# A change to a kernel

A Trainium2 kernel in raw Bass. Each change is traced through the code before it is run; then its result is given, and at the end why.

## The inputs

From the reference program:

~~~python
D_MODEL = 1024
BATCH = 1
SEQ = 256
DEPTH = 2
GRID_W = 64
CTX_LEN = 256
ATT_HEADS = 8
ATT_KV_HEADS = 2
ATT_HEAD_DIM = 64
ATT_GROUP = ATT_HEADS // ATT_KV_HEADS
WINDOW = 128
ATT_BLOCK = 128
ATT_SPAN = ATT_BLOCK + 2 * WINDOW
ROPE_THETA = 10000.0
ML_HEADS = 4
ML_QK_DIM = 64
ML_V_DIM = 128
ML_CHUNK = 64
ML_CONV = 5
GATE_CAP = 15.0
ATT_WIDTH = ATT_HEADS * ATT_HEAD_DIM
ATT_KV_WIDTH = ATT_KV_HEADS * ATT_HEAD_DIM
ML_QK_WIDTH = ML_HEADS * ML_QK_DIM
ML_WIDTH = ML_HEADS * ML_V_DIM
ML_GATES = 4 * ML_HEADS
MIX_WIDTH = ATT_WIDTH + ML_WIDTH
SPLIT_SIZES = (ATT_WIDTH, ATT_KV_WIDTH, ATT_KV_WIDTH, ML_QK_WIDTH, ML_QK_WIDTH, ML_WIDTH, ML_WIDTH, ML_GATES)
IN_WIDTH = ATT_WIDTH + 2 * ATT_KV_WIDTH + 2 * ML_QK_WIDTH + 2 * ML_WIDTH + ML_GATES
FFN_DIM = 2816
N_EXPERTS = 8
TOP_K = 2
EPS = 1e-6
HEAD_DIM = 64
N_MIX_HEADS = D_MODEL // HEAD_DIM
CONV_WIDTH = D_MODEL // 4
CONV_GROUPS = CONV_WIDTH // HEAD_DIM
RET_HEADS = (N_MIX_HEADS - CONV_GROUPS) // 2
def setup_inputs(seed=0):
    out = dict(first_inputs(seed))
    for name, value in second_inputs(seed + 1).items():
        if name != "x":
            out[name + "_2"] = value
    return out
def setup_inputs(seed=0):
    import zlib
    import numpy as np
    out = dict(_drawn_inputs(seed))
    spreads = {}
    factors = {'norm1_g': 3.488,
     'norm2_g': 3.143,
     'conv_b': 7.092,
     'attn_sink': 8.0,
     'g_att': 5.706,
     'g_ml': 7.583,
     'b_router': 8.0,
     'rel_bias_2': 5.198}
    for name, (base, spread) in spreads.items():
        noise = np.random.default_rng([zlib.crc32(name.encode()), seed]).standard_normal(out[name].shape)
        drawn = base * np.exp(spread * noise) if base else spread * noise
        out[name] = jnp.asarray(drawn.astype(out[name].dtype))
    for name, factor in factors.items():
        out[name] = (out[name] * factor).astype(out[name].dtype)
    return out
~~~

## The kernel

This version passes the check below. Parts that the changes do not touch are left out, as marked.

~~~python
import math
import numpy as np
import concourse.bass as bass
from concourse import mybir
from contextlib import ExitStack
F32 = mybir.dt.float32
F32R = mybir.dt.float32r
UNITS = 3
UNIT = 1024
BF16 = mybir.dt.bfloat16
ALU = mybir.AluOpType
ACT = mybir.ActivationFunctionType
AX = mybir.AxisListType
RING = 4
SLOT = 2048
FF = 2816
NF = FF // 128
NEG = -1.0e30
EPS = 1e-6
LN_EPS = 1e-5
ALPHA = (2.0 * 2) ** 0.25
def param_layout():
# ... lines 23 to 29 left out
    at, out = 0, {}
# ... lines 31 to 34 left out
def const_layout():
    names = [("I", 128), ("M1024", 128), ("M512", 128), ("M128", 128), ("M64", 128), ("R1", 128),
             ("SW", 128), ("R2", 128), ("cos1", 256), ("sin1", 256), ("cos2", 256), ("sin2", 256),
             ("sel", 16), ("eh", 512), ("den", 16), ("mf", 128), ("mb", 128), ("dec", 1536),
             ("oh", 384), ("cm", 256), ("pref", 8), ("tri", 128), ("one", 128), ("iota", 256)]
    at, out = 0, {}
    for n, w in names:
        out[n] = (at, w)
        at += w
    return out, at
def constants():
    lay, n = const_layout()
    C = np.zeros((128, n), np.float32)
    def put(name, a):
        o, w = lay[name]
        C[:a.shape[0], o:o + w] = a.reshape(a.shape[0], w)
# ... lines 51 to 56 left out
    def rot(half):
        R = np.zeros((128, 128))
        for m in range(128):
            if m % (2 * half) < half:
                R[m + half, m] = -1
            else:
                R[m - half, m] = 1
        return R
# ... lines 65 to 119 left out
    B = np.zeros((128, 384), np.float32)
# ... lines 121 to 124 left out
class Op:
    def __init__(self, fn, after, sem=None, val=0):
        self.fn, self.sem, self.val = fn, sem, val
        self.after = []
        self.marked = False
        self.case = None
        self.dma = sem is not None
        self.wait(*after)
    def wait(self, *after):
        for a in after:
            if isinstance(a, (list, tuple)):
                self.wait(*a)
            elif a is not None:
                a.marked = True
                self.after.append(a)
class Queue:
    def __init__(self, sem):
        self.sem, self.ops, self.pending = sem, [], []
    def do(self, fn, *after, case=None):
        op = Op(fn, after)
        op.case = case
        op.queue = id(self)
        op.wait(*self.pending)
        self.pending = []
        self.ops.append(op)
        return op
    def dma(self, fn, sem, val, *after):
        op = Op(fn, after, sem, val)
        op.wait(*self.pending)
        self.pending = []
        self.ops.append(op)
        return op
    def number(self):
        n = 0
        for op in self.ops:
            if op.marked and not op.dma:
                n += 1
                op.sem, op.val = self.sem, n
    def emit(self, e, wide_test=None):
        seen = {}
        at = 0
        while at < len(self.ops):
            case = self.ops[at].case
            end = at
            while end < len(self.ops) and self.ops[end].case == case:
                end += 1
            run = self.ops[at:end]
            at = end
            if case is None:
                self.emit_run(e, run, seen)
# ... lines 175 to 178 left out
            with e.Else():
                self.emit_run(e, run, seen, False)
    def emit_run(self, e, run, seen, *form):
        for op in run:
            need = {}
            for a in op.after:
                k = id(a.sem)
                if a.val > need.get(k, (None, 0))[1]:
                    need[k] = (a.sem, a.val)
            for k, (s, v) in need.items():
                if seen.get(k, 0) < v:
                    seen[k] = v
                    e.wait_ge(s, v)
            ins = op.fn(e, *form)
            if op.dma:
                ins.then_inc(op.sem, 16)
            elif op.marked:
                ins.then_inc(op.sem, 1)
def last_of_each(ops):
    last = {}
    for op in ops:
        last[op.queue] = op
    return list(last.values())
class Slot:
    def __init__(self, n):
        self.n, self.used, self.load, self.last = n, 0, None, []
class Seg:
    def __init__(self, slot, off, w):
        self.slot, self.off, self.w = slot, off, w
class Program:
    pass
def record():
    return []
def build(nc, np_cols, nc_cols, finish_plan):
    ctx = ExitStack()
    plan = []
    stream = []
    with ctx:
        def sb(name, cols, dt=F32):
            return ctx.enter_context(nc.sbuf_tensor(name, [128, cols], dt))
        def sem(name):
            return ctx.enter_context(nc.semaphore(name))
        PE, DV, AC, GP, SP = (Queue(sem(f"s_{x}")) for x in ("pe", "dve", "act", "pool", "sp"))
        s_ring = [sem(f"s_ring{i}") for i in range(RING)]
        s_load = [sem(f"s_load{i}") for i in range(6)]
        s_bias = [sem(f"s_bias{i}") for i in range(3)]
        s_out = sem("s_out")
        x_in = nc.dram_tensor("in_x", [128, 8 * 512], F32, kind="ExternalInput").ap()
        p_in = nc.dram_tensor("in_p", [128, np_cols], F32, kind="ExternalInput").ap()
        c_in = nc.dram_tensor("in_c", [128, nc_cols], F32, kind="ExternalInput").ap()
        r_in = nc.dram_tensor("in_r", [2, 1024], F32, kind="ExternalInput").ap()
        b_in = nc.dram_tensor("in_b", [128, 384], F32, kind="ExternalInput").ap()
        out_d = nc.dram_tensor("out_y", [128, 8 * 256], F32, kind="ExternalOutput").ap()
        scratch = nc.dram_tensor("bias_scratch", [6, 128, 384], F32, kind="Internal").ap()
        ring = sb("ring", RING * SLOT)
        PR = sb("params", np_cols)
        CS = sb("consts", nc_cols)
        CB = sb("constb", 384, BF16)
        XT = sb("XT", 8 * 512)
        HT = sb("HT", 8 * 512)
        BIAS = sb("BIAS", 6 * 256)
        MOD = sb("MOD", 192)
        MS = sb("MS", 64)
        small = sb("small", 256)
        CNT = sb("CNT", 8, mybir.dt.int32)
        def share(*tensors):
            with ExitStack() as part:
                return [part.enter_context(nc.sbuf_tensor(n_, [128, w_], d_)) for n_, w_, d_ in tensors]
        CROW, JUNK, arena = share(("CROW", 2048, F32), ("JUNK", 2048, BF16), ("arena", 18800, F32))
        banks = [ctx.enter_context(nc.psum_tensor(f"bank{i}", [128, 512], F32)) for i in range(8)]
        players, _ = param_layout()
        clay, _ = const_layout()
        def par(name, i=0, w=1, rows=128):
            o = players[name][0] + i
            return PR[0:rows, o:o + w]
        def con(name, i=0, w=None, rows=128):
            o, full = clay[name]
            w = full if w is None else w
            return CS[0:rows, o + i:o + i + w]
        def view(t, off, *dims):
            n = 1
            for d in dims:
                n *= d
            a = t[:, off:off + n]
            if len(dims) == 1:
                return a
            names = "abcd"[:len(dims)]
            return a.rearrange(f"p ({' '.join(names)}) -> p {' '.join(names)}",
                               **{names[i]: dims[i] for i in range(len(dims))})
        X = view(XT, 0, 8, 512)
        H = view(HT, 0, 8, 512)
        def seg(key, idx, r0, c0, w, parts=None):
            if not stream or stream[-1].used + w > SLOT:
                s = Slot(len(stream))
                n = s.n
                dst = ring[:, (n % RING) * SLOT:(n % RING + 1) * SLOT]
                s.load = Op(lambda e, n=n, dst=dst: e.dma_start(dst, W["w"][n]), (),
                            s_ring[n % RING], 16 * (n // RING + 1))
                stream.append(s)
            s = stream[-1]
            g = Seg(s, s.used, w)
            at = s.used
            for r_, c_, w_ in parts or [(r0, c0, w)]:
                plan.append((key, idx, r_, c_, w_, s.n, at))
                at += w_
            s.used += w
            return g
        def wap(g, c=0, w=None):
            w = g.w if w is None else w
            o = (g.slot.n % RING) * SLOT + g.off + c
            return ring[:, o:o + w]
        W = {}
        counts = {}
        free = [(b, []) for b in range(8)]
        def take():
            b, toks = free.pop(0)
            PE.pending += toks
            return b
        def give(b, *toks):
            free.append((b, list(toks)))
        def mm(out, lhsT, rhs, start, stop, *after, segs=()):
            op = PE.do(lambda e: e.matmul(out, lhsT, rhs, start=start, stop=stop,
                                          skip_group_check=True), *after)
            for g in segs:
                op.wait(g.slot.load)
                g.slot.last.append(op)
            return op
        def tr(out, in_, *after):
            return PE.do(lambda e: e.transpose(out, in_, con("I")), *after)
        def act(out, in_, func, *after, bias=0.0, scale=1.0, accum=None):
            if accum is None:
                return AC.do(lambda e: e.activation(out, in_, func, bias=bias, scale=scale), *after)
            return AC.do(lambda e: e.activation(out, in_, func, bias=bias, scale=scale, accum_out=accum),
                         *after)
        def copy(q, out, in_, *after):
            if q is AC:
                return AC.do(lambda e: e.copy(out, in_), *after)
            return q.do(lambda e: e.tensor_copy(out, in_), *after)
        def tt(out, a, b, op, *after, q=None):
            return (q or DV).do(lambda e: e.tensor_tensor(out, a, b, op), *after)
        def ts(out, a, s1, s2, op0, op1, *after, q=None):
            if s2 is None:
                return (q or DV).do(lambda e: e.tensor_scalar(out, a, s1, None, op0), *after)
            return (q or DV).do(lambda e: e.tensor_scalar(out, a, s1, s2, op0, op1), *after)
        def stt(out, a, s, b, op0, op1, *after):
            return DV.do(lambda e: e.scalar_tensor_tensor(out=out, in0=a, scalar=s, in1=b, op0=op0,
                                                          op1=op1), *after)
        def recip(out, a, *after):
            return DV.do(lambda e: e.reciprocal(out, a), *after)
        def clear(ap, *after):
            return GP.do(lambda e: e.memset(ap, 0.0), *after)
        def barrier():
            last = [q.ops[-1] for q in (PE, DV, AC, GP) if q.ops]
            for q in (PE, DV, AC, GP):
                q.pending += last
        def load(i, dst, src):
            return AC.dma(lambda e: e.dma_start(dst, src), s_load[i], 16)
        loads = [load(0, PR[:, :], p_in), load(1, CS[:, 0:1024], c_in[:, 0:1024]),
                 load(2, XT[:, :], x_in), load(3, CS[:, 1024:], c_in[:, 1024:])]
        bstage = view(arena, 0, 384)
        loads.append(load(4, bstage, b_in))
        loads.append(load(5, CROW[:, :].rearrange("p (c k) -> p c k", c=2), r_in.unsqueeze(0).to_broadcast([128, 2, 1024])))
        for q in (PE, DV, AC):
            q.pending += loads[:1]
        IB, WM0, WM1 = CB[:, 0:128], CB[:, 128:256], CB[:, 256:384]
        BI = view(BIAS, 0, 6, 256)
# ... lines 345 to 366 left out
        def MD(l):
            return view(MOD, 96 * l, 48, 2)
        def MSV(l, name):
            return view(MS, 32 * l + (0 if name == "n1g" else 16), 8, 2)
        def mod(l, m0, m1):
            b = take()
            for m in range(m0, m1):
                for k in range(8):
                    g = seg("w_mod", (l,), 128 * k, 128 * m, 128)
                    op = mm(banks[b][:, 2 * (m - m0):2 * (m - m0) + 2], wap(g), cond[:, k, :],
                            k == 0, k == 7, tc, segs=[g])
            n = m1 - m0
            o = tt(MD(l)[:, m0:m1, :], banks[b][:, 0:2 * n].rearrange("p (m c) -> p m c", c=2),
                   par(f"bmod{l}", m0, n).unsqueeze(2).to_broadcast([128, n, 2]), ALU.add, op)
            give(b, o)
            return o
        def mod_gain(l, name, chunk, *after):
            g = par(f"{name}{l}", 0, 8)
            return stt(MSV(l, name), MD(l)[:, 8 * chunk:8 * chunk + 8, :], 1.0,
                       g.unsqueeze(2).to_broadcast([128, 8, 2]), ALU.add, ALU.mult, *after)
# ... lines 387 to 391 left out
        def pump(n=1):
            for _ in range(n):
                if not mod_todo:
                    return
                l, m = mod_todo.pop(0)
                g = seg("w_mod.T", (l,), 128 * m, 0, 1024)
                for c in range(2):
                    o = DV.do(lambda e, g=g, c=c, l=l, m=m: e.tensor_tensor_reduce(
                        out=JUNK[:, 1024 * c:1024 * c + 1024], in0=wap(g), in1=crow[:, c, :], scale=1.0, scalar=0.0, op0=ALU.mult,
                        op1=ALU.add, accum_out=MD(l)[:, m, c:c + 1]), g.slot.load, trow, junk[c])
                    junk[c] = o
                g.slot.last.append(o)
                if m % 16 == 15:
                    m0 = m - 15
                    md = MD(l)[:, m0:m + 1, :]
                    o = tt(md, md, par(f"bmod{l}", m0, 16).unsqueeze(2).to_broadcast([128, 16, 2]), ALU.add, o)
                if m == 47:
                    mod_ready[l, 2] = mod_gain(l, "n2g", 4, o)
                if m == 15:
                    mod_ready[l, 1] = mod_gain(l, "n1g", 1, o)
        SQ = view(arena, 17264, 2, 512)
        RS = view(arena, 18288, 512)
        sq_free = [None, None]
        def each(after, k):
            return after[k] if isinstance(after, list) and len(after) == 8 else after
        def stats(src, nblk, n, mat, eps, after=None, rs=None):
            b = take()
            for k in range(nblk):
                s = act(SQ[:, k % 2, 0:n], src(k), ACT.Square, sq_free[k % 2], each(after, k))
                m = mm(banks[b][:, 0:n], mat, SQ[:, k % 2, 0:n], k == 0, k == nblk - 1, s)
                sq_free[k % 2] = m
            r = RS[:, 0:n] if rs is None else rs
            o = ts(r, banks[b][:, 0:n], eps, None, ALU.add, None, m)
            give(b, o)
            o = recip(r, r, o)
            return act(r, r, ACT.Sqrt, o)
        def adaln(l, name, shift, t0, after, mod_op):
# ... lines 429 to 435 left out
                for c, (u, v) in ((0, (256, 512)), (1, (0, 256))):
                    if u < t0:
                        continue
                    toks.append(act(H[:, k, u:v], H[:, k, u:v], ACT.Identity, o, mod_op,
                                    bias=md[:, 8 * shift + k, c:c + 1], scale=ms[:, k, c:c + 1]))
                out.append(toks)
            return out
        units = {}
        def new_units(UH, UL):
            units.update(hi=UH, lo=UL, n=0, free=[None] * UNITS)
        def split(g, case=None):
            u = units["n"] % UNITS
            units["n"] += 1
            hi = units["hi"][:, UNIT * u:UNIT * u + g.w]
            lo = units["lo"][:, UNIT * u:UNIT * u + g.w]
            raw, hi32 = wap(g), hi.bitcast(F32)
            a = AC.do(lambda e, *f: e.copy(hi, raw), g.slot.load, units["free"][u], case=case)
            b = DV.do(lambda e, *f: e.tensor_tensor(lo, raw, hi32, ALU.subtract), a, units["free"][u],
                      case=case)
            g.slot.last += [a, b]
            return hi, lo, u, b
        def split_rest(q, hi, lo, src, *after, case=None, form=None):
            a = AC.do(lambda e, *f: e.copy(hi, src), *after, case=case)
            b = DV.do(lambda e, *f: e.tensor_tensor(lo, src, hi.bitcast(F32), ALU.subtract), a, *after,
                      case=case)
            return b
        def gemm_split(key, idx, c0, hi, lo, n, nk=8, after=None, bank=None, col=0):
            b = take() if bank is None else bank
            dst = banks[b][:, col:col + n]
            for k0 in range(0, nk, 8):
                ks = range(k0, min(k0 + 8, nk))
                g = seg(key, idx, 0, 0, 128 * len(ks), [(128 * k, c0, 128) for k in ks])
                wh, wl, u, ready = split(g)
                for k in ks:
                    c = slice(128 * (k - k0), 128 * (k - k0) + 128)
                    mm(dst, wh[:, c], hi(k), k == 0, False, ready, after[k] if after else None)
                    mm(dst, wh[:, c], lo(k), False, False)
                    op = mm(dst, wl[:, c], hi(k), False, k == nk - 1)
                units["free"][u] = op
            return b, op
        pumping = [0]
        def gemm(key, idx, c0, rhs, n, nk=8, M=128, after=None):
            b = take()
            for k in range(nk):
                g = seg(key, idx, 128 * k, c0, M)
                op = mm(banks[b][0:M, 0:n], wap(g), rhs(k), k == 0, k == nk - 1,
                        after[k] if after else None, segs=[g])
            pump(pumping[0])
            return b, op
        def gemm_tok(key, idx, c0, w, lhs, toks, after=None):
            gs = [seg(key, idx, 128 * k, c0, w) for k in range(8)]
            for tb in toks:
                b = take()
                for k in range(8):
                    op = mm(banks[b][:, 0:w], lhs(k, tb), wap(gs[k]), k == 0, k == 7,
                            after[k] if after else None, segs=[gs[k]])
                pump(pumping[0])
                yield tb, b, op
        st = view(small, 32, 8, 8)
        st_i = [0]
        def softmax(P, s, scale, sink, *after):
            i = st_i[0] % 8
            st_i[0] += 1
            col = lambda j: st[:, i, j:j + 1]
            o = DV.do(lambda e: e.tensor_reduce(col(0), s, AX.X, ALU.max), *after)
            if sink is not None:
                o = ts(col(1), col(0), scale, sink, ALU.mult, ALU.max, o)
                o = ts(col(2), col(1), -1.0, None, ALU.mult, None, o)
            else:
# ... lines 505 to 507 left out
            def finish():
                o = ex
                if sink is not None:
                    o = tt(col(4), col(4), col(3), ALU.add, ex, es)
                o = recip(col(5), col(4), o)
                return ts(P, P, col(5), None, ALU.mult, None, o)
# ... lines 514 to 519 left out
        for l in range(2):
# ... lines 521 to 523 left out
            ht = adaln(l, "n1g", 0, 0, x_ready, mod_ready[l, 1])
            GP.pending += [PE.ops[-1]]
            Q = view(arena, 0, 4, 512)
            KZ = view(arena, 2048, 4, 512)
            V_A = view(arena, 4096, 4, 128)
            OM = view(arena, 4608, 4, 512)
            QM = view(arena, 6656, 2, 512)
            KMZ = view(arena, 7680, 4, 512)
            V_M = view(arena, 9728, 4, 512)
            CP = view(arena, 11776, 4, 520)
            GR = view(arena, 13856, 512)
            TMP = view(arena, 14368, 2, 512)
# ... lines 536 to 540 left out
            def rope(dst, src_ready, q_ap, i, R, cos, sin, w=256):
                b = take()
                m = mm(banks[b][:, 0:w], con(R), q_ap, True, True, src_ready)
                a = tt(TMP[:, i % 2, 0:w], banks[b][:, 0:w], con(sin), ALU.mult, m, tmp_free[i % 2])
                give(b, a)
                c = tt(dst, q_ap, con(cos), ALU.mult, a)
                d = tt(dst, dst, TMP[:, i % 2, 0:w], ALU.add, c)
                tmp_free[i % 2] = d
                return d
# ... lines 550 to 557 left out
            KA = TMP
            b, op = gemm("w_in", (l,), 512, lambda k: H[:, k, :], 512, after=ht)
            KF = view(arena, 15392, 512)
            KSW = view(arena, 15904, 512)
# ... lines 562 to 640 left out
            AT = H
            PB = view(arena, 11776, 3, 512)
            PT = view(arena, 14368, 2, 4, 256)
# ... lines 644 to 648 left out
            def scores(i):
                h, c, qb = tiles[i]
                nk = 512 if c else 256
                b = take()
                q0 = 256 * c + 128 * qb
                j = 2 * (h // 4) + h % 2
                op = mm(banks[b][:, 0:nk], Q[:, h // 2, q0:q0 + 128], KZ[:, j, 0:nk], True, not c)
                if c:
                    lo = 384 if qb == 0 else 256
                    op = mm(banks[b][:, lo:lo + 128], IB, WM0 if qb == 0 else WM1, False, True)
                sc[i] = (b, op)
            def weights(i):
                h, c, qb = tiles[i]
                n = 512 if c else 256
                b, op = sc.pop(i)
                ex, sm[i] = softmax(PB[:, i % 3, 0:n], banks[b][:, 0:n], 0.125, par(f"sink{l}", h),
                                    op, pb_free[i % 3])
                give(b, ex)
# ... lines 667 to 679 left out
            def values(i):
                h, c, qb = tiles[i]
                if qb == 0:
                    return
                nkb = 4 if c else 2
                r = 64 * (h % 2)
                u = (i // 2) % 2
                if h % 2 == 0:
                    ob_[0] = take()
                for kb in range(nkb):
                    m = mm(banks[ob_[0]][r:r + 64, 0:256], V_A[:, kb, 64 * (h // 4):64 * (h // 4) + 64],
                           PT[:, u, kb, :], kb == 0, kb == nkb - 1, pt[i - 1], pt[i])
                pt_free[u] = m
                if h % 2 == 1:
                    o = copy(DV, AT[:, h // 2, 256 * c:256 * c + 256], banks[ob_[0]][:, 0:256], m)
                    give(ob_[0], o)
# ... lines 696 to 700 left out
            ROW = view(arena, 0, 2, 512)
            LF = view(arena, 1024, 2, 512)
            BC = view(arena, 2048, 2, 512)
            MX = view(arena, 3072, 2, 512)
            MLN = view(arena, 11776, 2, 4, 512)[:, :, :, :]
            WD = view(arena, 15872, 2, 512)
            SWD = [view(arena, 0, 2048)]
# ... lines 708 to 722 left out
            def scan(out, a, c, init, o0, o1, *after):
                return DV.do(lambda e: e.tensor_tensor_scan(out, a, c, init, o0, o1), *after)
# ... lines 725 to 744 left out
            UC = small[:, 128:160]
            uc = copy(DV, UC, banks[b][:, 0:32], m)
            give(b, uc)
            MR = view(arena, 4096, 2, 512)
# ... lines 749 to 765 left out
            NUM = MLN
            NB = [view(arena, 4096, 512), view(arena, 5120 - 512 + 0, 512)]
            WT = view(arena, 15872, 2, 512)
            ST = view(arena, 4608 - 4608, 1)
            SWT = view(arena, 5120 - 5120, 1)
            wt_free = [None, None]
            SWR = view(HT, 2048, 4, 512)
# ... lines 773 to 778 left out
            def ml_scores(j):
                h, d, s = items[j]
                if j % 4 == 0:
                    nb = take()
                    op = mm(banks[nb][:, t0:512], con("eh", 128 * h, 128), MX[:, d, t0:512], True, True, nm)
                    nbk[j // 4] = (nb, op)
                    nb_users[j // 4] = []
                b = take()
                cover = ranges(d, s)[2]
                lo, hi = cover[0][0], cover[-1][1]
                op = mm(banks[b][:, lo:hi], KMZ[:, h, 128 * s:128 * s + 128], QM[:, h // 2, lo:hi], True, True)
                sck[j] = (b, op)
# ... lines 791 to 848 left out
            RH = view(arena, 1024, 4, 512)
# ... lines 850 to 870 left out
            for k in range(4):
                cat_att.append(stt(H[:, k, t0:512], H[:, k, t0:512], par(f"gatt{l}", k), RS[:, 0:nT], ALU.mult, ALU.mult, r))
            def residual(b, op, m, chunk, lo):
                toks = []
                for c, (u_, v_) in ((0, (256, 512)), (1, (0, 256))):
                    if u_ < lo:
                        continue
                    toks.append(stt(X[:, m, u_:v_], banks[b][:, u_ - lo:v_ - lo],
                                    md[:, 8 * chunk + m, c:c + 1], X[:, m, u_:v_], ALU.mult, ALU.add, op))
                give(b, toks)
                return toks
# ... lines 882 to 888 left out
            if l == 0:
                G = view(arena, 0, NF, 512)
                AS = view(arena, 11264, 2, 512)
# ... lines 892 to 910 left out
            else:
                LG = view(small, 0, 2, 8)
# ... lines 913 to 922 left out
                pref = con("pref").unsqueeze(1).to_broadcast([128, 2, 8])
                def top(src, oneh, val, tmp, *after):
                    o = DV.do(lambda e: e.tensor_reduce(val[:, :, 0:1], src, AX.X, ALU.max), *after)
                    o = tt(tmp, src, val[:, :, 0:1].to_broadcast([128, 2, 8]), ALU.is_equal, o)
                    o = tt(tmp, tmp, pref, ALU.mult, o)
                    o2 = DV.do(lambda e: e.tensor_reduce(val[:, :, 1:2], tmp, AX.X, ALU.max), o)
                    return tt(oneh, tmp, val[:, :, 1:2].to_broadcast([128, 2, 8]), ALU.is_equal, o2)
# ... lines 930 to 957 left out
                HTOK = None
# ... lines 959 to 965 left out
                HTOK = view(HTK, 0, 2, 1024)
                HGh, HGl = view(HGh, 0, 8, 256), view(HGl, 0, 8, 256)
                Gh, Gl = view(Gh, 0, NF, 256), view(Gl, 0, NF, 256)
                AS, GT = view(ASx, 0, 2, 512), view(GTx, 0, 2, 512)
                PK = view(PKx, 0, 2, 256)
                PW = view(PWx, 0, 2, 256)
                SC = view(SCx, 0, 2, 256)
                YS = view(HT, 0, 2, 1024)
                YA = view(HT, 2048, 8, 256)
# ... lines 975 to 985 left out
                free_of = {"pk": None, "pw": None, "sc": None, "hg": None, "g": None, "ys": None}
                def halves(q, fn, *after, case):
                    def go(e, wide):
                        if wide:
                            fn(e, 1)
                        return fn(e, 0)
                    return q.do(go, *after, case=case)
                def pick(e_):
# ... lines 994 to 998 left out
                    for d in range(8):
                        def go(e, wide, d=d):
                            n = 256 if wide else 128
                            dst = banks[bs[d // 2]][:, 256 * (d % 2):256 * (d % 2) + n]
                            for tb in range(2):
                                i = e.matmul(dst, HTOK[:, tb, 128 * d:128 * d + 128], PK[:, tb, 0:n],
                                             start=tb == 0, stop=tb == 1, skip_group_check=True)
                            return i
                        m = PE.do(go, o, htok, case=e_)
                        if d % 2:
                            def part(ap, wide):
                                return ap[:, :, 0:256 if wide else 128]
                            src = banks[bs[d // 2]][:, :].rearrange("p (d n) -> p d n", d=2)
                            hi, lo = HGh[:, d - 1:d + 1, :], HGl[:, d - 1:d + 1, :]
                            a = AC.do(lambda e, wide, hi=hi, src=src: e.copy(part(hi, wide), part(src, wide)),
                                      m, free_of["hg"], case=e_)
                            c = DV.do(lambda e, wide, hi=hi, lo=lo, src=src: e.tensor_tensor(
                                part(lo, wide), part(src, wide), part(hi, wide).bitcast(F32), ALU.subtract),
                                a, m, free_of["hg"], case=e_)
                            give(bs[d // 2], a, c)
# ... lines 1019 to 1021 left out
                def spread_ready(e_):
# ... lines 1023 to 1026 left out
                    for sbk in range(2):
                        for tb in range(2):
                            dst = banks[b][:, 256 * sbk + 128 * tb:256 * sbk + 128 * tb + 128]
                            src = PW[:, tb, 128 * sbk:128 * sbk + 128]
                            m = PE.do(lambda e, wide, dst=dst, src=src: e.transpose(dst, src, con("I")), o,
                                      case=e_)
                    free_of["pw"] = m
# ... lines 1034 to 1036 left out
                def spread(e_, ys, sc):
                    for q in range(4):
                        b = take()
                        def go(e, wide, q=q, b=b):
                            for d in (2 * q, 2 * q + 1):
                                dst = banks[b][:, 256 * (d % 2):256 * (d % 2) + 256]
                                for sbk in range(2 if wide else 1):
                                    i = e.matmul(dst, YS[:, sbk, 128 * d:128 * d + 128], SC[:, sbk, :],
                                                 start=sbk == 0, stop=sbk == (1 if wide else 0),
                                                 skip_group_check=True)
                            return i
                        m = PE.do(go, ys, sc, case=e_)
                        ya = YA[:, 2 * q:2 * q + 2, :]
                        src = banks[b][:, :].rearrange("p (d n) -> p d n", d=2)
                        if e_ == 0:
                            o = copy(DV, ya, src, m)
                        else:
                            o = tt(ya, ya, src, ALU.add, m)
                        give(b, o)
                    free_of["ys"] = free_of["sc"] = m
                    return o
                chunks = [(512 * j, min(512, FF - 512 * j)) for j in range(6)]
                gfree = {"as": None, "gt": None}
                gready = [None] * NF
                def up_unit(e_, key, c0, cw_, k0, nk_, bs):
                    g = seg(key, (0, e_), 0, 0, cw_ * nk_, [(128 * k, c0, cw_) for k in range(k0, k0 + nk_)])
                    wh, wl, u, ready = split(g, case=e_)
                    def go(e, wide):
                        for sbk in ((1, 0) if wide else (0,)):
                            for k in range(k0, k0 + nk_):
                                c = slice(cw_ * (k - k0), cw_ * (k - k0) + cw_)
                                p = slice(128 * sbk, 128 * sbk + 128)
                                dst = banks[bs[sbk]][:, 0:cw_]
                                e.matmul(dst, HGh[:, k, p], wh[:, c], start=k == 0, stop=False,
                                         skip_group_check=True)
                                e.matmul(dst, HGh[:, k, p], wl[:, c], start=False, stop=False,
                                         skip_group_check=True)
                                i = e.matmul(dst, HGl[:, k, p], wh[:, c], start=False, stop=k == 7,
                                             skip_group_check=True)
                        return i
                    op = PE.do(go, ready, hg, case=e_)
                    units["free"][u] = op
                    return op
                def gate(e_, j, ab, op):
                    c0, cw_ = chunks[j]
                    s = halves(AC, lambda e, h: e.activation(AS[:, h, 0:cw_], banks[ab[h]][:, 0:cw_], ACT.Silu,
                                                             bias=0.0, scale=1.0),
                               op, gfree["as"], case=e_)
                    o = halves(DV, lambda e, h: e.tensor_tensor(GT[:, h, 0:cw_], AS[:, h, 0:cw_],
                                                                banks[ab[2 + h]][:, 0:cw_], ALU.mult),
                               s, op, gfree["gt"], case=e_)
                    gfree["as"] = o
                    for b in ab[:2]:
                        give(b, s)
                    for b in ab[2:]:
                        give(b, o)
                    return o
                def turn(e_, j, o):
# ... lines 1095 to 1097 left out
                    def trs(e, h):
                        for q in range(nb_):
                            i = e.transpose(banks[bs[h]][:, 128 * q:128 * q + 128],
                                            GT[:, h, 128 * q:128 * q + 128], con("I"))
                        return i
                    m = halves(PE, trs, o, case=e_)
                    gfree["gt"] = m
                    f0 = c0 // 128
                    def src(h):
                        return banks[bs[h]][:, 0:cw_].rearrange("p (q n) -> p q n", n=128)
                    def dst(G_, h):
                        return G_[:, f0:f0 + nb_, 128 * h:128 * h + 128]
                    a = halves(AC, lambda e, h: e.copy(dst(Gh, h), src(h)), m, free_of["g"], case=e_)
                    c = halves(DV, lambda e, h: e.tensor_tensor(dst(Gl, h), src(h), dst(Gh, h).bitcast(F32),
                                                                ALU.subtract), a, m, free_of["g"], case=e_)
                    for b in bs:
                        give(b, a, c)
                    for f in range(f0, f0 + nb_):
                        gready[f] = [a, c]
                def down_unit(e_, k, yb):
                    g = seg("exp_w2", (0, e_), 128 * k, 0, 1024)
                    wh, wl, u, ready = split(g, case=e_)
                    def go(e, wide):
                        for sbk in ((1, 0) if wide else (0,)):
                            for hf in range(2):
                                dst = banks[yb[2 * sbk + hf]][:, :]
                                p = slice(128 * sbk, 128 * sbk + 128)
                                c = slice(512 * hf, 512 * hf + 512)
                                e.matmul(dst, Gh[:, k, p], wh[:, c], start=k == 0, stop=False,
                                         skip_group_check=True)
                                e.matmul(dst, Gh[:, k, p], wl[:, c], start=False, stop=False,
                                         skip_group_check=True)
                                i = e.matmul(dst, Gl[:, k, p], wh[:, c], start=False, stop=k == NF - 1,
                                             skip_group_check=True)
                        return i
                    op = PE.do(go, gready[k], ready, case=e_)
                    units["free"][u] = op
                    return op
                for q in (PE, DV, AC):
                    def load_counts(e, q=q):
                        for i in range(8):
                            counts[id(q), i] = e.value_load(CNT[0:1, i:i + 1], min_val=0, max_val=256)
                    q.do(load_counts, ocnt)
                late = None
                hg = pick(0)
                for e_ in range(8):
                    before = None
                    for j, (c0, cw_) in enumerate(chunks):
                        ab = [take() for _ in range(4)]
                        n_un = 4 if cw_ == 512 else 2
                        ops = []
                        for w_i, key in enumerate(("exp_w1", "exp_w3")):
                            for q in range(n_un):
                                nk_ = 8 // n_un
                                ops.append(up_unit(e_, key, c0, cw_, nk_ * q, nk_, ab[2 * w_i:2 * w_i + 2]))
                                step = w_i * n_un + q
                                if step == 0 and before is not None:
                                    before = (before[0], gate(e_, *before))
                                if step == 2 and before is not None:
                                    turn(e_, before[0], before[1])
                                if j == 1 and step == 4 and late is not None:
                                    last_add = late()
                                    late = None
                        before = (j, ab, ops[-1])
                    free_of["hg"] = ops[-1]
                    tail = gate(e_, *before)
                    sc = spread_ready(e_)
# ... lines 1165 to 1187 left out
        xs = slice(256, 512)
        UH, UL, XHt, XLt, tail_ = share(("UH2", UNITS * UNIT, F32R), ("UL2", UNITS * UNIT, F32R),
                                        ("XH", 2048, F32R), ("XL", 2048, F32R), ("arena2", 17700, F32))
        keep = [("k0", UNITS * UNIT, F32R), ("k1", UNITS * UNIT, F32R), ("k2", 2048, F32R), ("k3", 2048, F32R)]
        barrier()
        new_units(UH, UL)
        XH, XL = view(XHt, 0, 8, 256), view(XLt, 0, 8, 256)
        arena = tail_
        SQ, RS = view(tail_, 16136, 2, 512), view(tail_, 17160, 512)
        r = stats(lambda k: X[:, k, xs], 8, 256, con("M1024"), EPS, x_ready)
        x_ready = []
        def split_x(k, op):
            a = copy(AC, XH[:, k, :], X[:, k, xs], op)
            return [tt(XL[:, k, :], X[:, k, xs], XH[:, k, :].bitcast(F32), ALU.subtract, a), a]
        for k in range(8):
            o = stt(X[:, k, xs], X[:, k, xs], par("fg", k), RS[:, 0:256], ALU.mult, ALU.mult, r)
# ... lines 1204 to 1228 left out
        for l in range(2):
            RQ = view(arena, 0, 3, 256)
            RK = view(arena, 768, 6, 256)
            RV = view(arena, 2304, 2, 384)
            RG = view(arena, 3072, 3, 256)
            MQ = view(arena, 3840, 3, 256)
            MK = view(arena, 4608, 6, 256)
            MV = view(arena, 6144, 2, 384)
            CBb = view(arena, 6912, 2, 256)
            CC = view(arena, 7424, 2, 256)
            ZC = view(arena, 7936, 2, 260)
            TMP = view(arena, 8456, 2, 256)
            RO = view(arena, 8968, 3, 256)
            PB = view(arena, 9736, 3, 256)
            PT = view(arena, 10504, 2, 2, 256)
            SWR = view(arena, 11528, 6, 2, 256)
            TK = view(arena, 14600, 3, 256)
            SS = TK
            RR = view(arena, 15368, 3, 256)
# ... lines 1248 to 1254 left out
            tmp_free = [None, None]
            def rotary(dst, q_ap, ready, i):
                b = take()
                m = mm(banks[b][:, 0:256], con("R2"), q_ap, True, True, ready)
                a = tt(TMP[:, i % 2, :], banks[b][:, 0:256], con("sin2"), ALU.mult, m, tmp_free[i % 2])
                give(b, a)
                c = tt(q_ap, q_ap, con("cos2"), ALU.mult, a)
                toks = []
                for d_, r0, r1 in dst:
                    toks.append(tt(d_, q_ap[r0:r1, :], TMP[r0:r1, i % 2, :], ALU.add, c))
                tmp_free[i % 2] = toks
                return toks
# ... lines 1267 to 1324 left out
            CAT = view(HT, 0, 8, 256)
# ... lines 1326 to 1351 left out
            def head_means():
                for hp in range(3):
                    b = take()
                    m = mm(banks[b][:, 0:256], con("M64"), RO[:, hp, :], True, True, ro[hp])
                    ro[hp] = tt(RO[:, hp, :], RO[:, hp, :], banks[b][:, 0:256], ALU.subtract, m)
                    give(b, ro[hp])
            def head_deviations():
                for hp in range(3):
                    ro[hp] = stats(lambda k, hp=hp: RO[:, hp, :], 1, 256, con("M64"), LN_EPS, ro[hp],
                                   RR[:, hp, :])
            def head_outputs():
                for hp in range(3):
                    o = tt(RO[:, hp, :], RO[:, hp, :], RR[:, hp, :], ALU.mult, ro[hp])
                    tt(CAT[:, hp, :], RO[:, hp, :], RG[:, hp, :], ALU.mult, o)
# ... lines 1366 to 1369 left out
            def scores2(i):
                h, qb = tiles[i]
                nk = 128 * (qb + 1)
                b = take()
                op = mm(banks[b][:, 0:nk], MQ[:, h // 2, 128 * qb:128 * qb + 128], MK[:, h, 0:nk], True, True)
                S_ = SS[:, i % 3, 0:nk]
                o = stt(S_, banks[b][:, 0:nk], 0.125, BI[:, h, 256 - nk:256], ALU.mult, ALU.add, op,
                        bias_ready, sm.get(("free", i - 3)))
                give(b, o)
                sc[i] = o
            def weights2(i):
                h, qb = tiles[i]
                nk = 128 * (qb + 1)
                ex, sm[i] = softmax(PB[:, i % 3, 0:nk], SS[:, i % 3, 0:nk], 1.0, None, sc[i], pb_free[i % 3])
                sm["free", i] = ex
            def turned2(i):
                h, qb = tiles[i]
                p = sm.pop(i)()
                b = take()
                for kb in range(qb + 1):
                    m = tr(banks[b][:, 128 * kb:128 * kb + 128], PB[:, i % 3, 128 * kb:128 * kb + 128], p)
                pb_free[i % 3] = m
                u = (i // 2) % 2
                o = copy(AC, PT[:, u, 0:qb + 1, 128 * qb:128 * qb + 128],
                         banks[b][:, 0:128 * (qb + 1)].rearrange("p (k q) -> p k q", q=128), m, pt_free[u])
                give(b, o)
                pt[i] = o
# ... lines 1397 to 1434 left out
            AP_ = view(CV, 0, 2, 258)
            AC_ = view(CV, 520, 2, 256)
            SQ, RS = view(CV, 1032, 2, 512), view(CV, 2056, 512)
# ... lines 1438 to 1470 left out
            SQ, RS = view(tail_, 16136, 2, 512), view(tail_, 17160, 512)
# ... lines 1472 to 1476 left out
        W["w"] = nc.dram_tensor("in_w", [nslots, 128, SLOT], F32, kind="ExternalInput").ap()
        for s in stream:
            if s.n >= RING:
                s.load.wait(last_of_each(stream[s.n - RING].last))
            SP.ops.append(s.load)
        for q in (PE, DV, AC, GP, SP):
            q.number()
        def more_than_half(q):
            return lambda e, case: counts[id(q), case] > 128
        block = ctx.enter_context(nc.Block())
        @block.sync
        def _(e):
            SP.emit(e)
        @block.tensor
        def _(e):
            PE.emit(e, more_than_half(PE))
        @block.vector
        def _(e):
            DV.emit(e, more_than_half(DV))
        @block.scalar
        def _(e):
            AC.emit(e, more_than_half(AC))
            e.wait_ge(s_out, 16)
        @block.gpsimd
        def _(e):
            GP.emit(e)
    return plan, nslots
def pack_params(I):
    lay, n = param_layout()
    P = np.zeros((128, n), np.float32)
    def put(name, a):
        o, w = lay[name]
        P[:a.shape[0], o:o + w] = a.reshape(a.shape[0], w)
    def cols(v):
        return np.asarray(v).reshape(-1, 128).T
    def cols_k(v):
        v = np.asarray(v)
        return v.reshape(v.shape[0], -1, 128).transpose(2, 1, 0).reshape(128, -1)
# ... lines 1515 to 1536 left out
def kernel(**inputs):
    import concourse.bacc as _bacc
    from concourse.bass_utils import run_bass_kernel_spmd as _run
    I = {k: np.ascontiguousarray(v) for k, v in inputs.items()}
# ... lines 1541 to 1549 left out
    C, B = constants()
# ... lines 1551 to 1556 left out
~~~

## The check

Each version is built for the chip and then run in the instruction-level simulator with its race detector on. The run must end, and the outputs must be finite and agree with the reference within bounds. A version can fail by a data race, a semaphore race, a deadlock, NaN or inf, wrong values, a read of memory that it has not written, or a refusal by the build. The simulator fills memory that was never written with NaN and refuses most reads of bytes that still belong to an earlier tile. The race detector takes semaphore waits and drains, with what follows from them, as order. Queue order serves between TensorE's matmuls and transposes, except in the row-tile case below; on another engine it does not order a compute instruction's write after an earlier compute instruction's read, whatever the distance. It also counts as data races, when nothing orders them, two engines on one PSUM bank and 32-partition quadrant, reads included; two matmuls from different row tiles of one tiling mode into one bank and quadrant; and two Pool instructions in which different Q7 cores both read or both write the same 16 partitions, the cores being counted from each operand's start partition. A wait on an engine's compute instruction covers its earlier compute instructions. Most reads of SBUF or PSUM bytes last written under another tensor's name are refused, padding included.

## Change 1, to the kernel above

~~~diff
--- before.py
+++ after.py
@@ -201,7 +201,7 @@
     return list(last.values())
 class Slot:
     def __init__(self, n):
-        self.n, self.used, self.load, self.last = n, 0, None, []
+        self.n, self.used, self.load, self.last, self.place = n, 0, None, [], None
 class Seg:
     def __init__(self, slot, off, w):
         self.slot, self.off, self.w = slot, off, w
@@ -302,6 +302,8 @@
             for g in segs:
                 op.wait(g.slot.load)
                 g.slot.last.append(op)
+                if DV.ops:
+                    g.slot.place = (AC.ops[-1], DV.ops[-1])
             return op
         def tr(out, in_, *after):
             return PE.do(lambda e: e.transpose(out, in_, con("I")), *after)
@@ -401,6 +403,8 @@
                         op1=ALU.add, accum_out=MD(l)[:, m, c:c + 1]), g.slot.load, trow, junk[c])
                     junk[c] = o
                 g.slot.last.append(o)
+                if DV.ops:
+                    g.slot.place = (AC.ops[-1], DV.ops[-1])
                 if m % 16 == 15:
                     m0 = m - 15
                     md = MD(l)[:, m0:m + 1, :]
@@ -442,23 +446,31 @@
             return out
         units = {}
         def new_units(UH, UL):
-            units.update(hi=UH, lo=UL, n=0, free=[None] * UNITS)
-        def split(g, case=None):
+            units.update(hi=UH, lo=UL, n=0, free=[None] * UNITS,
+                         place=[(AC.ops[-1], DV.ops[-1])] * UNITS, last=(AC.ops[-1], DV.ops[-1]))
+        def used(u, op):
+            units["free"][u] = op
+            units["place"][u] = (AC.ops[-1], DV.ops[-1])
+        def ahead(q, i, u, g, fn, *after):
+            op = Op(fn, after)
+            op.queue = id(q)
+            places = [units["place"][u][i], units["last"][i]]
+            if g.slot.n >= RING and stream[g.slot.n - RING].place:
+                places.append(stream[g.slot.n - RING].place[i])
+            at = max(q.ops.index(p) for p in places) + 1
+            q.ops.insert(at, op)
+            return op
+        def split(g):
             u = units["n"] % UNITS
             units["n"] += 1
             hi = units["hi"][:, UNIT * u:UNIT * u + g.w]
             lo = units["lo"][:, UNIT * u:UNIT * u + g.w]
             raw, hi32 = wap(g), hi.bitcast(F32)
-            a = AC.do(lambda e, *f: e.copy(hi, raw), g.slot.load, units["free"][u], case=case)
-            b = DV.do(lambda e, *f: e.tensor_tensor(lo, raw, hi32, ALU.subtract), a, units["free"][u],
-                      case=case)
+            a = ahead(AC, 0, u, g, lambda e: e.copy(hi, raw), g.slot.load, units["free"][u])
+            b = ahead(DV, 1, u, g, lambda e: e.tensor_tensor(lo, raw, hi32, ALU.subtract), a, units["free"][u])
+            units["last"] = (a, b)
             g.slot.last += [a, b]
             return hi, lo, u, b
-        def split_rest(q, hi, lo, src, *after, case=None, form=None):
-            a = AC.do(lambda e, *f: e.copy(hi, src), *after, case=case)
-            b = DV.do(lambda e, *f: e.tensor_tensor(lo, src, hi.bitcast(F32), ALU.subtract), a, *after,
-                      case=case)
-            return b
         def gemm_split(key, idx, c0, hi, lo, n, nk=8, after=None, bank=None, col=0):
             b = take() if bank is None else bank
             dst = banks[b][:, col:col + n]
@@ -471,7 +483,7 @@
                     mm(dst, wh[:, c], hi(k), k == 0, False, ready, after[k] if after else None)
                     mm(dst, wh[:, c], lo(k), False, False)
                     op = mm(dst, wl[:, c], hi(k), False, k == nk - 1)
-                units["free"][u] = op
+                used(u, op)
             return b, op
         pumping = [0]
         def gemm(key, idx, c0, rhs, n, nk=8, M=128, after=None):
@@ -1060,7 +1072,7 @@
                 gready = [None] * NF
                 def up_unit(e_, key, c0, cw_, k0, nk_, bs):
                     g = seg(key, (0, e_), 0, 0, cw_ * nk_, [(128 * k, c0, cw_) for k in range(k0, k0 + nk_)])
-                    wh, wl, u, ready = split(g, case=e_)
+                    wh, wl, u, ready = split(g)
                     def go(e, wide):
                         for sbk in ((1, 0) if wide else (0,)):
                             for k in range(k0, k0 + nk_):
@@ -1075,7 +1087,7 @@
                                              skip_group_check=True)
                         return i
                     op = PE.do(go, ready, hg, case=e_)
-                    units["free"][u] = op
+                    used(u, op)
                     return op
                 def gate(e_, j, ab, op):
                     c0, cw_ = chunks[j]
@@ -1116,7 +1128,7 @@
                         gready[f] = [a, c]
                 def down_unit(e_, k, yb):
                     g = seg("exp_w2", (0, e_), 128 * k, 0, 1024)
-                    wh, wl, u, ready = split(g, case=e_)
+                    wh, wl, u, ready = split(g)
                     def go(e, wide):
                         for sbk in ((1, 0) if wide else (0,)):
                             for hf in range(2):
@@ -1131,7 +1143,7 @@
                                              skip_group_check=True)
                         return i
                     op = PE.do(go, gready[k], ready, case=e_)
-                    units["free"][u] = op
+                    used(u, op)
                     return op
                 for q in (PE, DV, AC):
                     def load_counts(e, q=q):
~~~

### Trace

1. Hunks in order.
- `Slot` gains `place`, initially None.
- `mm` and `pump` record `g.slot.place = (AC.ops[-1], DV.ops[-1])`.
- `new_units` adds `place` and `last`, taken at the call.
- `used` sets `free[u]` and `place[u]`.
- `ahead` inserts an Op into the middle of `AC.ops` or `DV.ops`, bypassing `do` and so `q.pending`.
- `split` uses `ahead` and loses `case`; `split_rest` goes.
- `gemm_split`, `up_unit` and `down_unit` call `used` and `split(g)`.
No new buffer, bank or semaphore appears; UH/UL units (1024 columns, 3 of them) and ring slots (2048 columns, 4 of them) are touched.

2. Python side. `AC.ops[-1]` exists from the loads, and `if DV.ops` guards DV. `q.ops.index(p)` compares by identity, since `Op` defines no equality; each p was taken from that same queue, component 0 for AC and 1 for DV. `op.queue = id(q)` feeds `last_of_each`. `case` is None from `Op.__init__`, so `emit_run` calls `op.fn(e)` with no form, matching `lambda e:`. `split_rest` has no printed caller. No crash follows from these lines.

3. Numbering. Could a middle insertion break counts? `number()` runs after all recording and counts marked ops in final list order, and `emit` follows the same order. Semaphore values therefore stay monotone per queue. This closes.

4. Case runs. A None op inside a run of case e_ ends that run: `self.ops[end].case == case` stops there, and the rest opens another If on the same count. Case 0 differs from None because the test is `case is None`. The If lines are partly left out, but already an expert could be entered in several runs: `late()` of expert e−1 issues inside expert e. Splits formerly ran in both branches, so unconditional execution writes the same bytes. `load_counts` still precedes every case op on its own queue, since those are appended later.

5. Unit reuse, middle trip. Split number 4 uses u=1. It waits on `units["free"][1]`, the PE op of split 1. The skill's completion rule is met by a real wait here. That PE op itself waited on `ready` (DV b), which waited on a, so DV's read of `hi32` and PE's reads of hi and lo all precede the overwrite. b waits on a and on the same free op. RAW for PE is through `ready`. No gap.

6. Ring reuse. `g.slot.last += [a, b]`; the load of slot n+4 waits on the last appended per queue. Does appended order equal queue order? Each split is inserted after `units["last"]`, so a and b are monotone. A DV `pump` op in a slot also holding a split could disagree, being appended at the end while b goes earlier. `pump` draws on `mod_todo`, the modulation work of the first two layers, whose `m == 47` result supplies the n2g gain ahead of the experts. No printed line mixes the two in one slot.

7. Deadlock by unit. a sits after `place[u]`, the queue ends when the PE op of unit u was recorded. Every AC or DV dependency of that PE op, and of earlier PE ops, existed then and lies at or before that place. So `free[u]` cannot need something behind a. b is put after the DV component of the same cuts. This closes.

8. Deadlock by load. The load of slot n waits on users of slot n−4. If they are mm users, `stream[n-4].place` is included. If they are splits, `units["last"]` covers them. SP also orders load n after load n−1, hence after users of slot n−5. In the expert loop slots hold two 1024-column units each (a 256-wide chunk has `n_un = 2`, 4·256 = 1024), all splits, so slots n−5 and n−4 are both before `last`. First trip: the four preceding slots are from before `new_units`, whose places are at or before the initial `last`. Last trip, down unit 21: the same pattern.
A mixed stream, such as slot 10 mm, 11 split, 12 to 14 mm, 15 split, would consult slot 11 only while SP needs slot 10. Whether the second program's left-out gemms form that is not visible.

9. Bypassed pending. `barrier()` puts waits in `q.pending`, then `new_units(UH, UL)` takes `last` before any op consumes them. Split 0 of the second program is thus placed right after the last pre-barrier AC op with `free` None, and waits only for `g.slot.load`. It writes UH2, which `share` may place over bytes used by the experts. Is the earlier PE read ordered?
Experts use 8·(5·8+4+22) = 528 splits, so unit 0 was last used by the third-last down unit. The slot load waits only on old splits, not on these matmuls. Order must come from the last AC ops before the barrier.

10. Closing that. After the last down matmuls the yb banks must be evacuated to YS, since `spread` reads YS from HT; then `YA` is added and X made. The evacuating lines are left out, so which queue does it is unknown. If AC takes a share, its wait on the final down op covers all earlier PE reads, and through `ready` DV's reads too. DV's last work follows `spread`, so b is ordered on the DV side. If only DV evacuates, a would race. The order of tensors in the expert `share` is left out as well.

11. The first `new_units`, for the experts, is also among left-out lines. Buffers under UH/UL would be CROW (2048), JUNK (1024 words) and low arena. CROW and JUNK belong to old DV pumps, and RH at arena 1024 to 3071 precedes the residual on which the later normalisation depends. Any AC op of that normalisation orders these accesses.

12. Later insertion against other neighbours. hi and lo have no other writers, raw is only read, and no PSUM bank is touched by a split. Moving splits before Silu or copies thus creates no bank conflict. Ops that followed a split used explicit tokens (`ready`, `give` tokens), not queue position.

13. Weighing. No printed line yields a certain fault. The riskiest access is the first UH2 copy, free of the barrier's waits; what would close it is the AC evacuation after `down_unit`, which is not printed. The mixed-slot hang is a smaller possibility. The unit and slot logic closes through `places.append(...)` and `units["last"]`. A pass is forecast, with a data race as the main alternative.

Verdict before the run: it passes the check (chance of passing: 60 in 100).

### Result

The version passed the check.

## Why change 1 passed

A near version deadlocked:

~~~text
DeadlockException: Deadlock detected!
simulate(): machine quiescent with 5 timeline(s) still parked — deadlock:
  Core 0: SP waits for PE, PE waits for DVE, DVE waits for ACT, ACT waits for SP.
  The program has branches, so an instruction said to be still to come may never run.
  Core 0: SP is stuck at I-1154 (DMACopy, kernel.py:275): s_pe (Sem100) is 1195 and must be >= 1246. PE I-17081 (Matmult, kernel.py:300) would add 1, but comes 1 instruction after I-17080, where PE is stuck; 296 more instructions would add to it.
[cut]
~~~

From that version to this one:

~~~diff
--- before.py
+++ after.py
@@ -202,5 +202,5 @@
 class Slot:
     def __init__(self, n):
-        self.n, self.used, self.load, self.last = n, 0, None, []
+        self.n, self.used, self.load, self.last, self.place = n, 0, None, [], None
 class Seg:
     def __init__(self, slot, off, w):
@@ -303,4 +303,6 @@
                 op.wait(g.slot.load)
                 g.slot.last.append(op)
+                if DV.ops:
+                    g.slot.place = (AC.ops[-1], DV.ops[-1])
             return op
         def tr(out, in_, *after):
@@ -402,4 +404,6 @@
                     junk[c] = o
                 g.slot.last.append(o)
+                if DV.ops:
+                    g.slot.place = (AC.ops[-1], DV.ops[-1])
                 if m % 16 == 15:
                     m0 = m - 15
@@ -448,8 +452,11 @@
             units["free"][u] = op
             units["place"][u] = (AC.ops[-1], DV.ops[-1])
-        def ahead(q, i, u, fn, *after):
+        def ahead(q, i, u, g, fn, *after):
             op = Op(fn, after)
             op.queue = id(q)
-            at = max(q.ops.index(units["place"][u][i]), q.ops.index(units["last"][i])) + 1
+            places = [units["place"][u][i], units["last"][i]]
+            if g.slot.n >= RING and stream[g.slot.n - RING].place:
+                places.append(stream[g.slot.n - RING].place[i])
+            at = max(q.ops.index(p) for p in places) + 1
             q.ops.insert(at, op)
             return op
@@ -460,6 +467,6 @@
             lo = units["lo"][:, UNIT * u:UNIT * u + g.w]
             raw, hi32 = wap(g), hi.bitcast(F32)
-            a = ahead(AC, 0, u, lambda e: e.copy(hi, raw), g.slot.load, units["free"][u])
-            b = ahead(DV, 1, u, lambda e: e.tensor_tensor(lo, raw, hi32, ALU.subtract), a, units["free"][u])
+            a = ahead(AC, 0, u, g, lambda e: e.copy(hi, raw), g.slot.load, units["free"][u])
+            b = ahead(DV, 1, u, g, lambda e: e.tensor_tensor(lo, raw, hi32, ALU.subtract), a, units["free"][u])
             units["last"] = (a, b)
             g.slot.last += [a, b]
~~~

The change moves each split earlier in the ACT and DVE queues, so the easy break is placing a copy ahead of work that its own load needs. The copy waits on `g.slot.load`, and that load waits on `last_of_each(stream[s.n - RING].last)`. If `mm` used that older slot, the load waits on a matmul, and matmuls depend on DVE and ACT work.

The near version took only the maximum of `units["place"][u][i]` and `units["last"][i]`, neither of which knows about those matmuls. Its message shows SP at a DMACopy with s_pe at 1195 of 1246, 51 short, then PE waiting for DVE, DVE for ACT and ACT for SP. A split adds only ACT and DVE ops to `slot.last`, so a wait of a ring load on s_pe points to a slot read directly by matmuls. Likely the parked ACT instruction is a split copy; the printed part does not name it.

This version records `g.slot.place = (AC.ops[-1], DV.ops[-1])`, once DVE has an op, at each `mm` that reads a slot through `segs`, and in `pump`, and `places.append(stream[g.slot.n - RING].place[i])` puts the split behind everything recorded before the last matmul of that slot. The rule comes from the code (in-order queues, ring reuse) and the message.

On a chip. No chip run of this version is shown, and a pass in the simulator leaves that open.

The trace in hindsight. Step 8 decided it: it follows load n to the users of slot n−4 and names `stream[n-4].place` as the guard, which is exactly what the near version lacks. Recounted: 8·(40+4+22) = 528 splits, and unit 0 last serves the third-last. 

Steps 10 and 11 rest on left-out lines: the evacuation after the down matmuls, the order of the expert buffers and the first `new_units`. Step 6 infers what `mod_todo` holds.

The result settles two doubts for this run: the race on the first UH2 copy, offered as the main alternative, is not reported in the passing version, and the mixed-slot hang of step 8 does not occur. Whether an ACT op orders that copy, or the bytes do not overlap, stays unprinted.

To carry over. When an instruction that waits on a ring load is moved earlier in an in-order queue, check that it stays behind every op that the last users of the slot being reloaded depend on, direct matmul readers included, not only the users of its own output buffer.
